# A change to a kernel

A Trainium2 kernel in raw Bass. Each change is traced through the code before it is run; then its result is given, and at the end why.

## The inputs

From the reference program:

~~~python
D_MODEL = 1024
BATCH = 1
SEQ = 512
DEPTH = 1
CHUNK = 64
Q_BLOCK = 128
TOKEN_BLOCK = 128
EPS = 1e-6
SB_HEADS = 8
SB_HEAD_DIM = 64
SB_WIDTH = SB_HEADS * SB_HEAD_DIM
MLA_HEADS = 8
MLA_NOPE_DIM = 64
MLA_ROPE_DIM = 32
MLA_QK_DIM = MLA_NOPE_DIM + MLA_ROPE_DIM
MLA_V_DIM = 64
MLA_Q_RANK = 384
MLA_KV_RANK = 256
MLA_WIDTH = MLA_HEADS * MLA_V_DIM
ROPE_THETA = 10000.0
MIX_WIDTH = SB_WIDTH + MLA_WIDTH
IN_SPLITS = (SB_WIDTH, 2 * SB_WIDTH, 3 * SB_WIDTH,
             3 * SB_WIDTH + MLA_Q_RANK,
             3 * SB_WIDTH + MLA_Q_RANK + MLA_KV_RANK)
IN_PROJ_WIDTH = 3 * SB_WIDTH + MLA_Q_RANK + MLA_KV_RANK + MLA_ROPE_DIM
PEER_HEADS = 8
PEER_N_KEYS = 128
PEER_N_EXPERTS = PEER_N_KEYS * PEER_N_KEYS
PEER_KEY_DIM = 256
PEER_HALF_DIM = PEER_KEY_DIM // 2
PEER_TOPK = 16
HEAD_DIM = 64
N_HEADS = D_MODEL // HEAD_DIM
ML_HEADS = N_HEADS // 4
FOX_HEADS = (N_HEADS - ML_HEADS) // 2
MOBA_HEADS = N_HEADS - ML_HEADS - FOX_HEADS
FOX_W = FOX_HEADS * HEAD_DIM
def setup_inputs(seed=0):
    out = dict(first_inputs(seed))
    for name, value in second_inputs(seed + 1).items():
        if name != "x":
            out[name + "_2"] = value
    return out
def setup_inputs(seed=0):
    import zlib
    import numpy as np
    out = dict(_drawn_inputs(seed))
    spreads = {}
    factors = {'attn_norm': 2.718,
     'cq_norm': 5.819,
     'ckv_norm': 3.772,
     'q_norm': 5.11,
     'k_norm': 5.144,
     'sb_out_norm': 5.322,
     'mla_out_norm': 5.332,
     'ffn_norm': 8.0,
     'peer_w_q': 5.248,
     'peer_sub_keys': 5.24,
     'peer_u': 5.77,
     'peer_v': 5.215,
     'b_ada_2': 7.261,
     'norm1_g_2': 8.0,
     'norm2_g_2': 22.819,
     'fox_f_bias_2': 25.389,
     'fox_q_g_2': 23.049,
     'fox_k_g_2': 25.532,
     'ml_conv_b_2': 64.0,
     'ml_i_bias_2': 64.0,
     'ml_f_bias_2': 43.493,
     'ml_h_g_2': 64.0,
     'moba_q_g_2': 24.601,
     'moba_k_g_2': 22.799,
     'ml_conv_w_2': 6.075}
    for name, (base, spread) in spreads.items():
        noise = np.random.default_rng([zlib.crc32(name.encode()), seed]).standard_normal(out[name].shape)
        drawn = base * np.exp(spread * noise) if base else spread * noise
        out[name] = __import__('jax').numpy.asarray(drawn.astype(out[name].dtype))
    for name, factor in factors.items():
        out[name] = (out[name] * factor).astype(out[name].dtype)
    return out
~~~

## The kernel

This version passes the check below. Parts that the changes do not touch are left out, as marked.

~~~python
from contextlib import ExitStack
import math
import numpy as np
import concourse.bass as bass
import concourse.mybir as mybir
F32 = mybir.dt.float32
F32R = mybir.dt.float32r
BF16 = mybir.dt.bfloat16
I32 = mybir.dt.int32
U32 = mybir.dt.uint32
ALU = mybir.AluOpType
ACT = mybir.ActivationFunctionType
AX = mybir.AxisListType.X
ds = bass.ds
P = 128
T = 512
TB = T // P
D = 1024
# ... lines 19 to 21 left out
SB_H, HD = 8, 64
SB_W = SB_H * HD
MLA_H, NOPE, ROPE, MLA_QK, MLA_V = 8, 64, 32, 96, 64
# ... lines 25 to 28 left out
PH, PK, PN, PD = 8, 16, 128, 128
ML_H, FOX_H, MOBA_H = 4, 6, 6
SM_H = FOX_H + MOBA_H
FOX_W, ML_W, MOBA_W = FOX_H * HD, ML_H * HD, MOBA_H * HD
# ... lines 33 to 43 left out
def program(nc, a, out):
    with ExitStack() as ctx:
        def sb(name, shape, dt=F32):
            return ctx.enter_context(nc.sbuf_tensor(name, shape, dt))
        def sb_twin(name, shape):
            offset = nc.sbuf_base
# ... lines 50 to 56 stand in the diff
        ident = sb("ident", [P, P])
# ... lines 58 to 68 left out
        GQ, GK = 2, 2 + SM_H
        gains = sb("gains", [P, GK + SM_H])
# ... lines 71 to 78 left out
        def view(start, *dims, of=None):
            n = math.prod(dims)
            assert start + n <= ARENA, (start, dims)
            ap = arena[:, start:start + n] if of is None else of[:, :]
            if len(dims) == 2:
                ap = ap.rearrange("p (a b) -> p a b", b=dims[1])
            if len(dims) == 3:
                ap = ap.rearrange("p (a b c) -> p a b c", b=dims[1], c=dims[2])
            return ap
# ... lines 88 to 122 left out
        def norm_T(tag, src, segments, dst, dstT, gain_cols=None, shift_cols=None, gain_row=None,
# ... lines 124 to 130 left out
            with nc.Block() as block:
# ... lines 132 to 140 left out
                def _(act):
# ... lines 142 to 152 left out
                    nc.scalar.activation(rstd[:, 0:ns, t], stat[:, 0:ns, t], ACT.Exp,
                                         scale=-0.5).then_inc(rstd_ready, 1)
# ... lines 155 to 210 left out
        def attention(tag, kind, heads, K, scratch, stage, q_gain, k_gain, v, dst, mask, kbias=None,
# ... lines 212 to 214 left out
            qT, kT = view(s0 + 768, 512), view(s0 + 1280, 512)
            probs = view(s0 + 1792, 2, 512)
            probsT = view(s0 + 2816, 2, 512)
# ... lines 218 to 220 left out
            q_ps, k_ps = psum[0], psum[1]
# ... lines 222 to 527 left out
        GT = 2 * P
        U_RING, V_RING, DIAG, Q_T, SC = 0, R * D, 2 * R * D, 2 * R * D + R * P, 2 * R * D + R * P + 2 * GT
        W_Q = SC + 2 * PH * 2 * PN
# ... lines 531 to 768 left out
        hT_flat = hT[:, :, :].rearrange("p k t -> p (k t)")
# ... lines 770 to 913 left out
        def after(engine, count, n):
            if n > 0:
                engine.wait_ge(count, n)
        (pads_zeroed, q_turned, k_turned, q_ready, k_ready, scored, logged, ready_for_exp, probs_ready, turned, turned_out,
         summed, stored) = attention_sems
        counts_from_zero(attention_sems)
# ... lines 920 to 931 stand in the diff
        peak, total, recip = sb("peak", [P, 2]), sb("total", [P, 2]), sb("recip", [P, 2])
        def unit_of(p, u):
            tb = 2 * p.group + u % 2
# ... lines 935 to 939 left out
        def head_due(p, slot, lead):
            at = slot + lead
            n = at // (2 * p.gap)
            return n + p.group * UNITS // 2 if at % (2 * p.gap) == 0 and 0 <= n < UNITS // 2 else None
        def head_bufs(p, head):
# ... lines 945 to 962 stand in the diff
            ins.then_inc(k_turned, 1)
        def copy_q(p, act, head):
            kind, h, n, qT, _ = head_bufs(p, head)
            K = MLA_QK if kind else HD
            act.wait_ge(pads_zeroed, p.group + 1)
            act.wait_ge(q_turned, head + 1)
            after(act, scored, 2 * (head - n) + 2)
            nc.scalar.activation(qT[0:K, :], p.q_ps[0:K, 0:GT], ACT.Copy,
                                 scale=gains[0:K, 0:1] if kind else float(HD) ** -0.5).then_inc(q_ready, 1)
        def copy_k(p, dve, head):
            kind, h, n, _, kT = head_bufs(p, head)
            K = MLA_QK if kind else HD
            dve.wait_ge(pads_zeroed, p.group + 1)
            dve.wait_ge(k_turned, head + 1)
# ... lines 977 to 982 left out
        def score(p, pe, u):
            kind, h, tb, n = unit_of(p, u)
            _, _, _, qT, kT = head_bufs(p, u // 2)
# ... lines 986 to 1005 left out
        def before_exp(p, dve, u):
# ... lines 1007 to 1021 left out
            nc.vector.tensor_tensor(p.work1[:, 0:n], s, p.work1[:, 0:n], ALU.subtract).then_inc(ready_for_exp, 1)
        def exponents(p, act, u):
            kind, h, tb, n = unit_of(p, u)
            act.wait_ge(ready_for_exp, u + 1)
            after(act, turned, u)
            if kind:
                after(act, stored, u - 1)
                nc.scalar.activation(p.probs[:, 0:n], p.s_ps[u % len(p.s_ps)][:, 0:n], ACT.Exp, bias=peak[:, u % 2:u % 2 + 1],
                                     accum_out=total[:, u % 2:u % 2 + 1]).then_inc(probs_ready, 1)
            else:
                nc.scalar.activation(p.probs[:, 0:n], p.work1[:, 0:n], ACT.Exp).then_inc(probs_ready, 1)
        def turn_probs(p, pe, u):
# ... lines 1034 to 1039 stand in the diff
        def copy_probs(p, engine, copy, u):
            kind, h, tb, n = unit_of(p, u)
            engine.wait_ge(turned, u + 1)
            after(engine, summed, u)
            copy(p.probsT[:, 0:n], p.t_ps[:, 0:n]).then_inc(turned_out, 1)
        def sum_values(p, pe, u):
# ... lines 1046 to 1052 stand in the diff
                ins = nc.tensor.matmul(p.o_ps, p.probsT[:, j * P:(j + 1) * P], v, start=(j == 0), stop=(j == tb))
            ins.then_inc(summed, 1)
        def store_out(p, dve, u):
            kind, h, tb, n = unit_of(p, u)
            dve.wait_ge(summed, u + 1)
            if kind:
# ... lines 1059 to 1061 left out
                nc.vector.tensor_scalar(rows[:, tb, SB_W + h * HD:SB_W + (h + 1) * HD], p.o_ps, r, None,
                                        ALU.mult).then_inc(stored, 1)
            else:
                nc.vector.tensor_copy(rows[:, tb, h * HD:(h + 1) * HD], p.o_ps).then_inc(stored, 1)
        hT_of = [hT_flat[:, g * KD * GT:(g + 1) * KD * GT].rearrange("p (k t) -> p k t", t=GT) for g in range(2)]
        att_a = att_places(0, 2, (0, 1, 2, 3, 4, 5, 6, 7),
                           [view(W_Q + i * GT, GT) for i in range(2)], [view(W_Q + 512 + i * GT, GT) for i in range(2)],
                           [view(W_Q + 1024 + i * GT, GT) for i in range(2)], [view(W_Q + 1536 + i * GT, GT) for i in range(2)],
# ... lines 1070 to 1076 stand in the diff
        A_SLOTS = range(-3, 2 * UNITS + 8)
        with nc.Block() as block:
# ... lines 1079 to 1086 left out
            def _(pe):
                for slot in A_SLOTS:
                    if (u := due(att_a, slot, 6)) is not None:
                        sum_values(att_a, pe, u)
                    if (u := due(att_a, slot, 4)) is not None:
                        turn_probs(att_a, pe, u)
# ... lines 1093 to 1099 stand in the diff
                for slot in A_SLOTS:
                    if (u := due(att_a, slot, 3)) is not None:
                        exponents(att_a, act, u)
                    if (u := due(att_a, slot, 1)) is not None:
# ... lines 1104 to 1118 left out
        w_q = view(W_Q, KD, 2 * PD)
        w_q_loaded, q_summed, q_copied = sem("w_q_loaded"), sem("q_summed"), sem("q_copied")
        sc_summed, sc_copied = sem("sc_summed"), sem("sc_copied")
# ... lines 1122 to 1194 left out
        q_T = view(Q_T, 2, GT)
        sc = view(SC, 2, PH, 2 * PN)
# ... lines 1197 to 1216 left out
        u_in = [sem(f"u_in{i}") for i in range(R)]
# ... lines 1218 to 1224 stand in the diff
        w_o_b_loaded = sem("w_o_b_loaded")
        B_TBS = range(2, 4)
        B0 = 4
        BE = B0 + att_b.gap * UNITS + 4
# ... lines 1229 to 1233 left out
        def dve_count(n):
# ... lines 1235 to 1270 stand in the diff
        X2, Y2 = PROJ_SB + 7680, PROJ_SB + 10752
        proj2_of = [view(PROJ_SB, 2, 3 * SM_W), view(12288, 2, 3 * SM_W)]
        mvo_of = [view(PROJ_SB + 4608, 2, 2 * ML_W), view(16896, 2, 2 * ML_W)]
        conv_k = view(PROJ_SB + 5632, 2, T)
# ... lines 1275 to 1280 left out
        late = hT_flat[:, 2048:4096]
# ... lines 1282 to 1300 left out
        TILES_2 = [(MV0, ML_W), (MO0, ML_W), (0, 384), (BQ0, 384), (384, 384), (BQ0 + 384, 384), (768, 384), (BQ0 + 768, 384),
# ... lines 1302 to 1313 left out
        w_2_loaded, in2_summed, in2_copied = [sem("w_2_even"), sem("w_2_odd")], sem("in2_summed"), sem("in2_copied")
# ... lines 1315 to 1318 left out
        g2_turned, cols_ready = sem("g2_turned"), sem("cols_ready")
# ... lines 1320 to 1325 left out
        def load_w_2(sync, t):
            if t == 8:
                sync.wait_ge(gates_zeroed, 1)
                for c0, n, at in ((FF0, FOX_H, 0), (MF0, ML_H, MF), (MI0, ML_H, NG + MF)):
                    sync.dma_start(w_g_a[:, :, at:at + n], w_in_2[:, :, c0:c0 + n]).then_inc(w_2_loaded[0], 16)
                sync.dma_start(w_mq_a, w_in_2[:, :, MQK0:MQK0 + ML_W]).then_inc(w_2_loaded[0], 16)
                return
            after(sync, in2_summed, t - 1)
            c0, n = TILES_2[t]
            sync.dma_start(tile_2(t), w_in_2[:, :, c0:c0 + n]).then_inc(w_2_loaded[t % 2], 16)
# ... lines 1336 to 1408 left out
        def gates_turn(pe, g, ps):
            r = slice(MF, MF + ML_H)
            pe.wait_ge(g2_floor, g + 1)
            for i, rows_of in enumerate((gate_of[g].top, gate_of[g].floor)):
                for b in range(2):
                    ins = nc.tensor.transpose(ps[:, (2 * i + b) * ML_H:(2 * i + b + 1) * ML_H],
                                              rows_of[r, (2 * g + b) * P:(2 * g + b + 1) * P], ident[r, r])
            ins.then_inc(g2_turned, 1)
        def gates_cols(dve, g, ps):
            dve.wait_ge(g2_turned, g + 1)
            nc.vector.tensor_copy(ml_cols.rearrange("p i b h -> p (i b h)"), ps[:, 0:4 * ML_H]).then_inc(cols_ready, 1)
# ... lines 1420 to 1422 left out
        def conv_sum(dve, g, j):
            src, o = conv_in_of[g], conv_out_of[g][:, j, :]
# ... lines 1425 to 1478 left out
        def o2_copy(act, g, k):
            act.wait_ge(y2_turned, KD * g + k + 1)
            nc.scalar.copy(hT_of[g][:, k, :], psum[4 + k % 4][:, 0:GT]).then_inc(y2_copied, 1)
# ... lines 1482 to 1487 left out
        def o2_add(dve, g, b, banks):
# ... lines 1489 to 1491 left out
            for half in range(2):
                c = slice(half * 512, (half + 1) * 512)
                nc.vector.tensor_tensor(rows[:, tb, c], banks[half][:, :], gate_row[:, c], ALU.mult)
            dve.drain()
# ... lines 1496 to 1503 stand in the diff
            p.U0, p.E0, p.H0, p.L0 = (2 + g) * UNITS, 2 * UNITS + 2 * SM_H * g, UNITS + SM_H * g, UNITS + 2 * ML_H * g
            return p
        def due2(p, slot, stage):
            at = slot - p.offsets[stage]
            return at // p.gap if at % p.gap == 0 and 0 <= at // p.gap < UNITS else None
        def head2_due(p, slot, lead):
            at = slot + lead
            return at // (2 * p.gap) if at % (2 * p.gap) == 0 and 0 <= at // (2 * p.gap) < SM_H else None
        def unit2(p, u):
            tb = 2 * p.g + u % 2
            return u // 2, tb, (tb + 1) * P, u // 2 >= SM_H
        def turn_head2(p, pe, h):
            if h == 0:
                pe.wait_ge(r2_scaled, 2 * p.g + 2)
            pe.wait_ge(q_ready, p.H0 + h)
            pe.wait_ge(k_ready, p.H0 + h)
            for b in range(2):
                ins = nc.tensor.transpose(p.q_ps[0:HD, b * P:(b + 1) * P], proj2_of[p.g][:, b, h * HD:(h + 1) * HD], ident[:, :])
            ins.then_inc(q_turned, 1)
            for tb in range(2 * p.g + 2):
                ins = nc.tensor.transpose(p.k_ps[0:HD, tb * P:(tb + 1) * P],
# ... lines 1525 to 1539 stand in the diff
            t = slice(u % 2 * P, u % 2 * P + P)
            if u >= 2:
                if unit2(p, u - 2)[3]:
# ... lines 1543 to 1549 stand in the diff
                    pe.wait_ge(g2_done, p.g + 1)
                nc.tensor.matmul(s, conv_q_of[p.g][r, j, t], conv_k[r, j, 0:n], start=True, stop=True)
                o, m = p.decay_ps[u % 2][:, 0:n], MF + h - SM_H
                nc.tensor.matmul(o, ident[MF:MF + ML_H, m:m + 1].to_broadcast([ML_H, P]), gate_of[p.g].bias[MF:MF + ML_H, 0:n],
                                 start=True, stop=False)
            else:
                o = s
                pe.wait_ge(q_ready, p.H0 + h + 1)
                pe.wait_ge(k_ready, p.H0 + h + 1)
                if p.rows_in_k:
                    if h == 0:
                        pe.wait_ge(row_moved, 16 * SM_H)
# ... lines 1562 to 1599 left out
        def turn_probs2(p, pe, u):
            h, tb, n, ml = unit2(p, u)
            if ml:
                pe.wait_ge(ready_for_exp, p.U0 + u + 1)
            else:
                pe.wait_ge(probs_ready, p.E0 + u + 1)
            pe.wait_ge(turned_out, p.U0 + u)
# ... lines 1607 to 1609 left out
        def copy_probs2(p, engine, copy, u):
            h, tb, n, ml = unit2(p, u)
            engine.wait_ge(turned, p.U0 + u + 1)
            engine.wait_ge(summed, p.U0 + u)
            copy(p.probsT[:, 0:n], p.t_ps[:, 0:n]).then_inc(turned_out, 1)
        def sum_values2(p, pe, u):
# ... lines 1616 to 1625 stand in the diff
            r, t = recip2[:, u % 4:u % 4 + 1], total2[:, u % 4:u % 4 + 1]
            dve.wait_ge(summed, p.U0 + u + 1)
            if ml:
                nc.vector.scalar_tensor_tensor(out=r, in0=t, scalar=-1.0, in1=ml_cols[:, 1, u % 2, h - SM_H:h - SM_H + 1],
                                               op0=ALU.mult, op1=ALU.max)
                dve.drain()
                nc.vector.tensor_tensor(t, t, r, ALU.max)
# ... lines 1633 to 1642 stand in the diff
        U2 = I0 + 85
        Y0 = U2 + 3 * UNITS + 6
        O2_0 = Y0 + 10
# ... lines 1646 to 1651 stand in the diff
                if k == 0:
                    pe.wait_ge(b_normed, 8)
# ... lines 1654 to 1681 left out
                                           start=(kk == 0), stop=(kk == KD - 1))
# ... lines 1683 to 1703 stand in the diff
            if O2_0 <= slot < O2_0 + 2 * KD:
# ... lines 1705 to 1709 left out
        def block2_act(act, slot):
# ... lines 1711 to 1760 left out
            if (u := due2(att2_a, slot - U2, 3)) is not None:
                exponents2(att2_a, act, u)
            if (u := due2(att2_a, slot - U2, 1)) is not None:
# ... lines 1764 to 1769 stand in the diff
                gate_rms(act, 0)
            if Y0 + 1 <= slot < Y0 + 1 + KD:
                o2_copy(act, 0, slot - Y0 - 1)
        def block2_dve(dve, slot):
            if slot == 2:
                dve.wait_ge(b_squared, 8)
                nc.vector.tensor_scalar(stat[:, 0, 0:2], stat[:, 0, 0:2], 1.0 / D, EPS, ALU.mult, ALU.add).then_inc(b_mean, 1)
            if slot in (4, 5):
                b = slot - 4
                dve.wait_ge(b_rstd, 3)
                nc.vector.tensor_scalar(rows[:, b, :], x[:, b, :], rstd[:, 0, b:b + 1], None, ALU.mult).then_inc(b_normed, 1)
# ... lines 1781 to 1788 left out
            if slot == I0 + 7 * KD:
                dve.wait_ge(in2_summed, 7)
                nc.vector.memset(w_g_a, 0.0).then_inc(gates_zeroed, 1)
                dve.wait_ge(sc_copied, 2 * PH)
# ... lines 1793 to 1796 left out
                gates_add(dve, 0, psum[4])
# ... lines 1798 to 1804 stand in the diff
                conv_sum(dve, 0, slot - G0 - 8)
            if slot == G0 + 13:
                nc.vector.tensor_copy(conv_tail, conv_in_of[0][:, :, GT:])
            if (u := due2(att2_a, slot - U2, 7)) is not None:
# ... lines 1809 to 1816 stand in the diff
                gate_apply(dve, 0, ml_gain_a)
# ... lines 1818 to 1822 left out
        with nc.Block() as block:
            @block.sync
            def _(sync):
                for Q in range(1, PH + 1):
                    load_w_q(sync, Q)
                sync.wait_ge(stored, 2 * UNITS)
                for i, (k0, k1) in enumerate(((0, 6), (6, 8))):
                    sync.dma_start(w_o_b[i], w_o_all[:, k0:k1, :]).then_inc(w_o_b_loaded, 16)
                for Q in range(PH + 1, 2 * PH):
                    load_w_q(sync, Q)
                    if Q == PH + 2:
                        sync.wait_ge(o1_added, 4)
                        for name, col0, n, r0 in GATE_BIAS:
# ... lines 1836 to 1844 stand in the diff
                    load_w_out_a(sync, i)
            @block.gpsimd
            def _(pool):
# ... lines 1848 to 1854 left out
                for i in range(STEPS + 1):
                    for j in range(PK):
                        if i == 2 * PH + 5 and j == 0:
                            pool.wait_ge(q_copied, 2 * PH)
                            pool.wait_ge(sc_summed, 2 * PH)
# ... lines 1860 to 1875 left out
            def _(pe):
# ... lines 1877 to 1888 left out
                def in_background(slot):
                    if (u := due(att_b, slot, 6)) is not None:
                        sum_values(att_b, pe, u)
                    if (u := due(att_b, slot, 4)) is not None:
                        turn_probs(att_b, pe, u)
# ... lines 1894 to 1900 stand in the diff
                        n = slot - O1_0
# ... lines 1902 to 1909 left out
                            turn_h(k)
# ... lines 1911 to 1916 stand in the diff
                                                  ident[:, :])
                    ins.then_inc(b_turned, 1)
                def turn_h(k):
                    if k == 0:
                        pe.wait_ge(b_normed, 6)
# ... lines 1922 to 1927 left out
                for Q in range(3):
                    for c in range(2):
# ... lines 1930 to 1943 stand in the diff
            def _(act):
# ... lines 1945 to 1952 left out
                def spread(s, j):
# ... lines 1954 to 1958 left out
                    nc.scalar.activation(diag[:, m % R, :], ident[:, :], ACT.Copy,
                                         scale=coef[:, s % 2, j:j + 1]).then_inc(diag_ready, 1)
                def in_background(slot):
# ... lines 1962 to 1981 left out
                    if BE + 5 <= slot < BE + 5 + KD:
                        k = slot - BE - 5
                        act.wait_ge(b_turned, k + 1)
                        nc.scalar.activation(hT_of[1][:, k, :], psum[4 + k % 4][:, 0:GT], ACT.Copy,
                                             scale=col("sb_out_norm", k)).then_inc(b_copied, 1)
# ... lines 1987 to 1991 left out
                    if slot == N4_0 + 2:
# ... lines 1993 to 1995 left out
                        nc.scalar.activation(rstd[:, 0, 2:4], stat[:, 0, 2:4], ACT.Exp, scale=-0.5).then_inc(b_rstd, 1)
                    if N4_0 + 5 <= slot < N4_0 + 5 + KD // 2:
# ... lines 1998 to 2012 stand in the diff
                            if j not in DVE_J:
# ... lines 2014 to 2023 stand in the diff
            def _(dve):
# ... lines 2025 to 2075 left out
                    nc.vector.tensor_scalar(share[:, s % TB, :], best_exp, best_sum, None, ALU.mult).then_inc(chosen, 1)
                    dve.drain()
# ... lines 2078 to 2087 stand in the diff
                    after(dve, diag_ready, pe_count((s - 1) * PK))
                    nc.vector.tensor_tensor(coef[:, s % 2, :], gelu, share[:, s % TB, :], ALU.mult).then_inc(coef_ready, 1)
                def add_value(s, j):
# ... lines 2091 to 2093 left out
                    nc.vector.scalar_tensor_tensor(out=x[:, tb, :], in0=v_ring[:, n % R, :], scalar=coef[:, s % 2, j:j + 1],
                                                   in1=x[:, tb, :], op0=ALU.mult, op1=ALU.add).then_inc(v_taken, 1)
                def add(tb):
                    dve.wait_ge(v_used, pe_count((tb + 1) * PH * PK))
# ... lines 2098 to 2102 left out
                def in_background(slot):
                    if (u := due(att_b, slot, 7)) is not None:
# ... lines 2105 to 2111 stand in the diff
                        for s in range(2):
                            nc.vector.tensor_scalar(stat[:, s, 2:4], stat[:, s, 2:4], 1.0 / SB_W, EPS, ALU.mult,
                                                    ALU.add).then_inc(b_mean, 1)
                    if slot in (BE + 3, BE + 4):
                        tb = 2 + slot - BE - 3
                        dve.wait_ge(b_rstd, 1)
                        for s, c0 in enumerate((0, SB_W)):
                            o = rows[:, tb, c0:c0 + 512]
                            nc.vector.tensor_scalar(o, o, rstd[:, s, tb:tb + 1], None, ALU.mult).then_inc(b_normed, 1)
# ... lines 2121 to 2128 left out
                    if slot in (N4_0 + 3, N4_0 + 4):
                        tb = 2 + slot - N4_0 - 3
                        dve.wait_ge(b_rstd, 2)
                        nc.vector.scalar_tensor_tensor(out=rows[:, tb, :], in0=x[:, tb, :], scalar=rstd[:, 0, tb:tb + 1],
                                                       in1=ffn_gain[:, :], op0=ALU.mult, op1=ALU.mult).then_inc(b_normed, 1)
# ... lines 2134 to 2139 left out
                for i in range(STEPS + 1):
                    s = i + AHEAD
                    for j in range(PK):
# ... lines 2143 to 2146 left out
                        if i >= 1 and j == 0:
# ... lines 2148 to 2154 stand in the diff
                                choose_half(s, j // 2)
# ... lines 2156 to 2209 left out
        with nc.Block() as block:
# ... lines 2211 to 2269 left out
            def _(dve):
# ... lines 2271 to 2276 left out
                for i in range(S0):
# ... lines 2278 to 2290 left out
                    if i == 8:
# ... lines 2292 to 2300 stand in the diff
        with nc.Block() as block:
# ... lines 2302 to 2336 left out
            def _(dve):
                gates_cols(dve, 1, psum[3])
                for slot in B_SLOTS:
                    if (u := due2(att2_b, slot, 7)) is not None:
                        store_out2(att2_b, dve, u)
                    if (u := due2(att2_b, slot, 5)) is not None:
                        copy_probs2(att2_b, dve, nc.vector.tensor_copy, u)
# ... lines 2344 to 2350 stand in the diff
                def row_tile(k):
# ... lines 2352 to 2551 left out
~~~

## The check

Each version is built for the chip and then run in the instruction-level simulator with its race detector on. The run must end, and the outputs must be finite and agree with the reference within bounds. A version can fail by a data race, a semaphore race, a deadlock, NaN or inf, wrong values, a read of memory that it has not written, or a refusal by the build. The simulator fills memory that was never written with NaN and refuses most reads of bytes that still belong to an earlier tile.

## Change 1, to the kernel above

~~~diff
--- before.py
+++ after.py
@@ -50,7 +50,10 @@
             return sb(name, shape), nc.alloc_sbuf_tensor_at(name + "_r", shape, F32R, offset=offset)
         def sem(name):
             return ctx.enter_context(nc.semaphore(name))
-        psum = [ctx.enter_context(nc.psum_tensor(f"bank{i}", [P, 512], F32)) for i in range(8)]
+        psum = [ctx.enter_context(nc.psum_tensor(f"bank{i}", [P, 512], F32)) for i in range(2)]
+        h_ps = ctx.enter_context(nc.psum_tensor("h_ps", [P, D], F32))
+        psum += [h_ps[:, 0:512], h_ps[:, 512:1024]]
+        psum += [ctx.enter_context(nc.psum_tensor(f"bank{i}", [P, 512], F32)) for i in range(4, 8)]
         x = sb("x", [P, TB, D])
         rows, rows_r = sb_twin("rows", [P, TB, D])
         hT, hT_r = sb_twin("hT", [P, KD, T])
@@ -920,12 +923,12 @@
         UNITS = 4 * SB_H
         class Att:
             pass
-        def att_places(group, gap, offsets, sb_kT, mla_kT, sb_qT, mla_qT, s_ps, t_ps, o_ps, k_ps, q_ps, scratch, q_beside_o):
+        def att_places(group, gap, offsets, sb_kT, mla_kT, sb_qT, mla_qT, s_ps, t_ps, o_ps, k_ps, q_ps, scratch, shared):
             p = Att()
             p.group, p.gap, p.offsets = group, gap, offsets
             p.n_max = 2 * P * (group + 1)
             p.kT, p.qT = (sb_kT, mla_kT), (sb_qT, mla_qT)
-            p.q_beside_o = q_beside_o
+            p.shared = shared
             p.s_ps, p.t_ps, p.o_ps, p.k_ps, p.q_ps = s_ps, t_ps, o_ps, k_ps, q_ps
             p.work0, p.work1, p.probs, p.probsT = (scratch[:, i * p.n_max:(i + 1) * p.n_max] for i in range(4))
             return p
@@ -945,18 +948,23 @@
             kind, h = head // SB_H % 2, head % SB_H
             n = len(p.kT[kind])
             return kind, h, n, p.qT[kind][head % n], p.kT[kind][head % n]
-        def turn_head(p, pe, head):
+        def turn_q(p, pe, head):
             kind, h, _, _, _ = head_bufs(p, head)
             K = MLA_QK if kind else HD
-            if p.q_beside_o:
+            if p.shared:
                 after(pe, stored, 2 * head - 2)
             after(pe, q_ready, head)
-            after(pe, k_ready, head)
             for i in range(2):
                 tb = 2 * p.group + i
                 src = q_up[:, tb, h * K:(h + 1) * K] if kind else proj_sb[:, tb, h * K:(h + 1) * K]
                 ins = nc.tensor.transpose(p.q_ps[0:K, i * P:(i + 1) * P], src, ident[:, :])
             ins.then_inc(q_turned, 1)
+        def turn_k(p, pe, head):
+            kind, h, _, _, _ = head_bufs(p, head)
+            K = MLA_QK if kind else HD
+            after(pe, k_ready, head)
+            if p.shared:
+                after(pe, turned_out, 2 * head - 1)
             for tb in range(2 * p.group + 2):
                 src = k_full[:, tb, h * K:(h + 1) * K] if kind else proj_sb[:, tb, SB_W + h * K:SB_W + (h + 1) * K]
                 ins = nc.tensor.transpose(p.k_ps[0:K, tb * P:(tb + 1) * P], src, ident[:, :])
@@ -1034,6 +1042,8 @@
             kind, h, tb, n = unit_of(p, u)
             pe.wait_ge(probs_ready, u + 1)
             after(pe, turned_out, u)
+            if p.shared and (u + 1) // 2 + 1 <= UNITS:
+                pe.wait_ge(k_ready, (u + 1) // 2 + 1)
             for j in range(tb + 1):
                 ins = nc.tensor.transpose(p.t_ps[:, j * P:(j + 1) * P], p.probs[:, j * P:(j + 1) * P], ident[:, :])
             ins.then_inc(turned, 1)
@@ -1046,7 +1056,7 @@
             kind, h, tb, n = unit_of(p, u)
             pe.wait_ge(turned_out, u + 1)
             after(pe, stored, u)
-            if p.q_beside_o and u // 2 + 2 <= UNITS:
+            if p.shared and u // 2 + 2 <= UNITS:
                 pe.wait_ge(q_ready, u // 2 + 2)
             for j in range(tb + 1):
                 v = v_all[:, j, h * HD:(h + 1) * HD] if kind else proj_sb[:, j, 2 * SB_W + h * HD:2 * SB_W + (h + 1) * HD]
@@ -1070,7 +1080,7 @@
                            psum[0:2], psum[2], psum[3][:, 0:HD], psum[4], psum[5], hT_flat[:, 2048:4096], False)
         att_b = att_places(1, 4, (0, 1, 2, 3, 4, 5, 6, 7),
                            [view(Q_UP, 512)], [view(Q_UP + 512, 512)], [view(Q_UP + 1024, GT)], [view(Q_UP + 1280, GT)],
-                           psum[4:5], psum[5], psum[7][:, GT:GT + HD], psum[6], psum[7], hT_flat[:, 2048:4096], True)
+                           psum[4:5], psum[5], psum[7][:, GT:GT + HD], psum[5], psum[7], hT_flat[:, 2048:4096], True)
         w_o_all = a["w_o"][0].rearrange("(k p) n -> p k n", p=P)
         w_o_a = [view(SC, 4, D), view(0, 4, D)]
         w_o_loaded = sem("w_o_loaded")
@@ -1093,7 +1103,8 @@
                     if (u := due(att_a, slot, 0)) is not None:
                         score(att_a, pe, u)
                     if (head := head_due(att_a, slot, 3)) is not None:
-                        turn_head(att_a, pe, head)
+                        turn_q(att_a, pe, head)
+                        turn_k(att_a, pe, head)
             @block.scalar
             def _(act):
                 act.preload_act_table_set("natural_log_exp_and_others")
@@ -1218,7 +1229,7 @@
         v_in = [sem(f"v_in{i}") for i in range(R)]
         u_used, v_used, pre_ready, gelu_ready = sem("u_used"), sem("v_used"), sem("pre_ready"), sem("gelu_ready")
         coef_ready, diag_ready, y_added = sem("coef_ready"), sem("diag_ready"), sem("y_added")
-        v_taken = sem("v_taken")
+        v_taken, h_placed = sem("v_taken"), sem("h_placed")
         b_squared, b_mean, b_rstd, b_normed, b_turned, b_copied = norm_sems
         counts_from_zero(norm_sems)
         w_o_b = [view(PROJ_SB, 6, D), view(K_FULL, 2, D)]
@@ -1235,36 +1246,38 @@
             return n // PK * len(DVE_J) + sum(j < n % PK for j in DVE_J)
         def pe_count(n):
             return n - dve_count(n)
+        qs_ps = psum[6]
         def query_due(i):
             if i < PH - 3:
-                return i + 3
-            return i - 13 + PH if 0 <= i - 13 < PH else None
+                return [(i + 3, 1)]
+            if 12 <= i < 16:
+                return [(PH + 2 * (i - 12), 0), (PH + 2 * (i - 12) + 1, 8)]
+            return []
         def query(pe, Q, c):
             pe.wait_ge(w_q_loaded, 16 * Q + 16)
-            after(pe, q_copied, Q)
+            after(pe, sc_copied, Q)
             if Q == PH and c == 0:
                 pe.wait_ge(b_copied, 2 * KD)
             for k in range(KD):
-                ins = nc.tensor.matmul(psum[2][:, c * GT:(c + 1) * GT], w_q[:, k, c * PD:(c + 1) * PD],
+                ins = nc.tensor.matmul(qs_ps[:, c * GT:(c + 1) * GT], w_q[:, k, c * PD:(c + 1) * PD],
                                        hT_of[Q // PH][:, k, :], start=(k == 0), stop=(k == KD - 1))
             ins.then_inc(q_summed, 1)
         def copy_query(act, Q):
             act.wait_ge(q_summed, 2 * Q + 2)
             after(act, sc_summed, Q)
-            nc.scalar.copy(q_T.rearrange("p c t -> p (c t)"), psum[2][:, :]).then_inc(q_copied, 1)
+            nc.scalar.copy(q_T.rearrange("p c t -> p (c t)"), qs_ps[:, :]).then_inc(q_copied, 1)
         def half_scores(pe, Q):
             pe.wait_ge(q_copied, Q + 1)
-            after(pe, sc_copied, Q)
             for i in range(2):
                 for c in range(2):
-                    ins = nc.tensor.matmul(psum[3][:, (2 * i + c) * PN:(2 * i + c + 1) * PN], q_T[:, c, i * P:(i + 1) * P],
+                    ins = nc.tensor.matmul(qs_ps[:, (2 * i + c) * PN:(2 * i + c + 1) * PN], q_T[:, c, i * P:(i + 1) * P],
                                            keysT[:, Q % PH + c * PH, :], start=True, stop=True)
             ins.then_inc(sc_summed, 1)
         def copy_scores(act, Q):
             act.wait_ge(sc_summed, Q + 1)
             if Q >= PH:
                 act.wait_ge(chosen, Q + 1)
-            nc.scalar.copy(sc[:, :, Q % PH, :], psum[3][:, :].rearrange("p (i n) -> p i n", i=2)).then_inc(sc_copied, 1)
+            nc.scalar.copy(sc[:, :, Q % PH, :], qs_ps[:, :].rearrange("p (i n) -> p i n", i=2)).then_inc(sc_copied, 1)
         C0 = 17 * PK + 3
         SM_QK = 2 * SM_W
         NG = 36
@@ -1496,8 +1509,10 @@
             nc.vector.tensor_tensor(x[:, tb, :], x[:, tb, :], rows[:, tb, :], ALU.add).then_inc(o2_added, 1)
         class Att2:
             pass
-        def att2_places(g, gap, offsets, q_lead, s_ps, decay_ps, t_ps, o_ps, k_ps, q_ps, qT, kT, probs, probsT, work0, rows_in_k):
+        def att2_places(g, gap, offsets, q_lead, s_ps, decay_ps, t_ps, o_ps, k_ps, q_ps, qT, kT, probs, probsT, work0, rows_in_k,
+                        o_beside_s):
             p = Att2()
+            p.o_beside_s = o_beside_s
             p.g, p.gap, p.offsets, p.q_lead, p.n_max = g, gap, offsets, q_lead, GT * (g + 1)
             p.s_ps, p.decay_ps, p.t_ps, p.o_ps, p.k_ps, p.q_ps = s_ps, decay_ps, t_ps, o_ps, k_ps, q_ps
             p.qT, p.kT, p.probs, p.probsT, p.work0, p.rows_in_k = qT, kT, probs, probsT, work0, rows_in_k
@@ -1525,15 +1540,18 @@
                                           proj2_of[tb // 2][:, tb % 2, SM_W + h * HD:SM_W + (h + 1) * HD], ident[:, :])
             ins.then_inc(k_turned, 1)
         def copy_q2(p, act, h):
-            act.wait_ge(q_turned, p.H0 + h + 1)
+            act.wait_ge(k_turned if p.o_beside_s else q_turned, p.H0 + h + 1)
             act.wait_ge(scored, p.U0 + 2 * (h - len(p.qT)) + 2 if h >= len(p.qT) else p.U0)
             nc.scalar.activation(p.qT[h % len(p.qT)][0:HD, :], p.q_ps[0:HD, 0:GT], ACT.Copy,
                                  scale=gains[0:HD, GQ + h:GQ + h + 1]).then_inc(q_ready, 1)
-        def copy_k2(p, dve, h):
-            dve.wait_ge(k_turned, p.H0 + h + 1)
-            dve.wait_ge(scored, p.U0 + 2 * (h - len(p.kT)) + 2 if h >= len(p.kT) else p.U0)
-            nc.vector.tensor_scalar(p.kT[h % len(p.kT)][0:HD, :], p.k_ps[0:HD, 0:p.n_max], gains[0:HD, GK + h:GK + h + 1], None,
-                                    ALU.mult).then_inc(k_ready, 1)
+        def copy_k2(p, engine, scaled, h):
+            engine.wait_ge(k_turned, p.H0 + h + 1)
+            engine.wait_ge(scored, p.U0 + 2 * (h - len(p.kT)) + 2 if h >= len(p.kT) else p.U0)
+            scaled(p.kT[h % len(p.kT)][0:HD, :], p.k_ps[0:HD, 0:p.n_max], gains[0:HD, GK + h:GK + h + 1]).then_inc(k_ready, 1)
+        def scaled_dve(out, src, gain):
+            return nc.vector.tensor_scalar(out, src, gain, None, ALU.mult)
+        def scaled_act(out, src, gain):
+            return nc.scalar.activation(out, src, ACT.Copy, scale=gain)
         def score2(p, pe, u):
             h, tb, n, ml = unit2(p, u)
             s = p.s_ps[u % 2][:, 0:n]
@@ -1543,7 +1561,11 @@
                     pe.wait_ge(ready_for_exp, p.U0 + u - 1)
                 else:
                     pe.wait_ge(probs_ready, p.E0 + u - 1)
+            if p.o_beside_s and u >= 3:
+                pe.wait_ge(stored, p.U0 + u - 2)
             if ml:
+                if p.o_beside_s and u > 2 * SM_H:
+                    pe.wait_ge(logged, p.L0 + u - 2 * SM_H)
                 j, r = (h - SM_H) // 2, slice((h - SM_H) % 2 * HD, (h - SM_H) % 2 * HD + HD)
                 if h == SM_H:
                     pe.wait_ge(conv_ready, p.g + 1)
@@ -1616,10 +1638,15 @@
             h, tb, n, ml = unit2(p, u)
             pe.wait_ge(turned_out, p.U0 + u + 1)
             pe.wait_ge(stored, p.U0 + u)
+            if p.o_beside_s and u + 1 < UNITS:
+                if unit2(p, u + 1)[3]:
+                    pe.wait_ge(ready_for_exp, p.U0 + u + 2)
+                else:
+                    pe.wait_ge(probs_ready, p.E0 + u + 2)
             for j in range(tb + 1):
                 v = (mvo_of[j // 2][:, j % 2, (h - SM_H) * HD:(h - SM_H + 1) * HD] if ml else
                      proj2_of[j // 2][:, j % 2, SM_QK + h * HD:SM_QK + (h + 1) * HD])
-                ins = nc.tensor.matmul(p.o_ps, p.probsT[:, j * P:(j + 1) * P], v, start=(j == 0), stop=(j == tb))
+                ins = nc.tensor.matmul(p.o_ps[u % 2], p.probsT[:, j * P:(j + 1) * P], v, start=(j == 0), stop=(j == tb))
             ins.then_inc(summed, 1)
         def store_out2(p, dve, u):
             h, tb, n, ml = unit2(p, u)
@@ -1633,10 +1660,11 @@
                 dve.drain()
             nc.vector.reciprocal(r, t)
             dve.drain()
-            nc.vector.tensor_scalar(rows[:, tb, h * HD:(h + 1) * HD], p.o_ps, r, None, ALU.mult).then_inc(stored, 1)
-        att2_a = att2_places(0, 3, (0, 1, 2, 3, 4, 5, 6, 7), 2, [psum[4], psum[2]], [psum[4][:, GT:], psum[2][:, GT:]], psum[5],
-                             psum[3][:, 0:HD], psum[6], psum[7], [late[:, 1024:1280]], [late[:, 1280:1536]],
-                             [late[:, 256:512], late[:, 512:768]], late[:, 768:1024], late[:, 0:256], False)
+            nc.vector.tensor_scalar(rows[:, tb, h * HD:(h + 1) * HD], p.o_ps[u % 2], r, None, ALU.mult).then_inc(stored, 1)
+        att2_a = att2_places(0, 3, (0, 1, 2, 3, 4, 5, 7, 8), 2, psum[4:6], [psum[7]] * 2, psum[6],
+                             [psum[5][:, GT:GT + HD], psum[4][:, GT:GT + HD]], psum[7][:, GT:], psum[7],
+                             [late[:, 1024:1280]], [late[:, 1280:1536]],
+                             [late[:, 256:512], late[:, 512:768]], late[:, 768:1024], late[:, 0:256], False, True)
         I0 = 15
         G0 = I0 + 72
         R0 = I0 + 49
@@ -1646,6 +1674,7 @@
         def block2_pe(pe, slot):
             if slot == 1:
                 pe.wait_ge(b_copied, 2 * KD)
+                pe.wait_ge(sc_copied, 2 * PH)
                 gate_rows(pe, G1)
             if 6 <= slot < 6 + KD:
                 k = slot - 6
@@ -1683,21 +1712,18 @@
             if 0 <= t < 10 and k == KD - 1:
                 ins.then_inc(in2_summed, 1)
             if slot == G0 + 4:
-                pe.wait_ge(sc_copied, 2 * PH)
-                gates_turn(pe, 0, psum[3])
+                pe.wait_ge(in2_copied, 8)
+                gates_turn(pe, 0, psum[7])
             if (u := due2(att2_a, slot - U2, 6)) is not None:
-                if u == 0:
-                    pe.wait_ge(cols_ready, 1)
                 sum_values2(att2_a, pe, u)
             if (u := due2(att2_a, slot - U2, 4)) is not None:
                 turn_probs2(att2_a, pe, u)
             if (u := due2(att2_a, slot - U2, 0)) is not None:
-                if u == 1:
-                    pe.wait_ge(q_copied, 2 * PH)
                 score2(att2_a, pe, u)
             if (h := head2_due(att2_a, slot - U2, 4)) is not None:
                 if h == 0:
                     pe.wait_ge(in2_copied, 10)
+                    pe.wait_ge(cols_ready, 1)
                 turn_head2(att2_a, pe, h)
             if Y0 <= slot < Y0 + KD:
                 o2_turn(pe, 0, slot - Y0)
@@ -1764,6 +1790,7 @@
                 exp_decay2(att2_a, act, u)
             if (h := head2_due(att2_a, slot - U2, 2)) is not None:
                 copy_q2(att2_a, act, h)
+                copy_k2(att2_a, act, scaled_act, h)
             if slot == Y0:
                 gate_square(act, 0)
             if slot == Y0 + 2:
@@ -1798,7 +1825,7 @@
             if slot == G0 + 2:
                 gates_sum(dve, 0)
             if slot == G0 + 5:
-                gates_cols(dve, 0, psum[3])
+                gates_cols(dve, 0, psum[7])
             if slot in (G0 + 3, G0 + 4):
                 conv_sum(dve, 0, slot - G0 - 3)
             if slot in (G0 + 10, G0 + 11):
@@ -1809,8 +1836,6 @@
                 store_out2(att2_a, dve, u)
             if (u := due2(att2_a, slot - U2, 2)) is not None:
                 before_exp2(att2_a, dve, u)
-            if (h := head2_due(att2_a, slot - U2, 2)) is not None:
-                copy_k2(att2_a, dve, h)
             if slot == Y0 + 1:
                 gate_reduce(dve, 0)
             if slot == Y0 + 3:
@@ -1836,9 +1861,7 @@
                             sync.dma_start(gate_bias[r0:r0 + n, col0:col0 + 1], a[name].rearrange("o n -> n o")).then_inc(bias_loaded, 16)
                         for t in range(2):
                             load_w_2(sync, t)
-                    if Q == 2 * PH - 2:
-                        load_w_2(sync, 2)
-                for t in range(3, len(TILES_2)):
+                for t in range(2, len(TILES_2)):
                     load_w_2(sync, t)
                 sync.dma_start(ml_gain_a, a["ml_h_g_2"].to_broadcast([P, ML_W])).then_inc(ml_gain_loaded, 16)
                 for i in range(3):
@@ -1894,7 +1917,9 @@
                     if (u := due(att_b, slot, 0)) is not None:
                         score(att_b, pe, u)
                     if (head := head_due(att_b, slot, 4)) is not None:
-                        turn_head(att_b, pe, head)
+                        turn_q(att_b, pe, head)
+                    if (head := head_due(att_b, slot, 2)) is not None:
+                        turn_k(att_b, pe, head)
                     if BE + 5 <= slot < BE + 5 + KD:
                         turn_mixed(slot - BE - 5)
                     if O1_0 <= slot < O1_0 + 2 * KD:
@@ -1911,6 +1936,7 @@
                 def turn_mixed(k):
                     if k == 0:
                         pe.wait_ge(b_normed, 4)
+                        pe.wait_ge(sc_copied, PH)
                     after(pe, b_copied, k - 3)
                     for i, tb in enumerate(B_TBS):
                         ins = nc.tensor.transpose(psum[4 + k % 4][:, i * P:(i + 1) * P], rows[:, tb, k * P:(k + 1) * P],
@@ -1930,14 +1956,14 @@
                         query(pe, Q, c)
                     half_scores(pe, Q)
                 for i in range(STEPS + 1):
-                    Q = query_due(i)
                     for j in range(PK):
                         if i >= 1 and j not in DVE_J:
                             values(i - 1, j)
-                        if Q is not None and j in (1, 4):
-                            query(pe, Q, j // 4)
-                        if Q is not None and j == 7:
-                            half_scores(pe, Q)
+                        for Q, j0 in query_due(i):
+                            if j in (j0, j0 + 3):
+                                query(pe, Q, (j - j0) // 3)
+                            if j == j0 + 5:
+                                half_scores(pe, Q)
                         in_background(i * PK + j - B0)
                         block2_pe(pe, i * PK + j - C0)
             @block.scalar
@@ -1998,15 +2024,25 @@
                         for k in range(2 * (slot - N4_0 - 5), 2 * (slot - N4_0 - 5) + 2):
                             act.wait_ge(b_turned, KD + k + 1)
                             nc.scalar.copy(hT_of[1][:, k, :], psum[4 + k % 4][:, 0:GT]).then_inc(b_copied, 1)
+                def place_h(tb):
+                    after(act, u_used, tb * PH * PK)
+                    if tb >= 2:
+                        act.wait_ge(b_normed, tb + 4)
+                    for half in range(2):
+                        c = slice(half * 512, (half + 1) * 512)
+                        ins = nc.scalar.copy(h_ps[:, c], rows[:, tb, c])
+                    ins.then_inc(h_placed, 1)
                 act.preload_act_table_set("natural_log_exp_and_others")
+                place_h(0)
                 for Q in range(3):
                     copy_query(act, Q)
                     copy_scores(act, Q)
                     if Q < AHEAD:
                         share_exp(Q)
                 for i in range(STEPS + 1):
-                    Q = query_due(i)
                     for j in range(PK):
+                        if i % PH == 0 and j == 0 and 1 <= i // PH < TB:
+                            place_h(i // PH)
                         if i >= 1:
                             if j == 0:
                                 gelus(i - 1)
@@ -2014,10 +2050,11 @@
                                 spread(i - 1, j)
                         if i + AHEAD < STEPS and j == 5:
                             share_exp(i + AHEAD)
-                        if Q is not None and j == 5:
-                            copy_query(act, Q)
-                        if Q is not None and j == 8:
-                            copy_scores(act, Q)
+                        for Q, j0 in query_due(i):
+                            if j == j0 + 4:
+                                copy_query(act, Q)
+                            if j == j0 + 6:
+                                copy_scores(act, Q)
                         in_background(i * PK + j - B0)
                         block2_act(act, i * PK + j - C0)
             @block.vector
@@ -2078,10 +2115,10 @@
                 def dot(s, j):
                     n, tb = s * PK + j, s // PH
                     dve.wait_ge(u_in[n % R], 16 * (n // R) + 16)
-                    if tb == 2 and s % PH == 0 and j == 0:
-                        dve.wait_ge(b_normed, 6)
+                    if s % PH == 0 and j == 0:
+                        dve.wait_ge(h_placed, tb + 1)
                     nc.vector.scalar_tensor_tensor(out=u_ring[:, n % R, :], in0=u_ring[:, n % R, :], scalar=1.0,
-                                                   in1=rows[:, tb, :], op0=ALU.mult, op1=ALU.mult,
+                                                   in1=h_ps[:, :], op0=ALU.mult, op1=ALU.mult,
                                                    accum_out=pre[:, s % 2, j:j + 1]).then_inc(u_used, 1)
                 def weigh(s):
                     dve.wait_ge(gelu_ready, s + 1)
@@ -2105,7 +2142,7 @@
                         store_out(att_b, dve, u)
                     if (u := due(att_b, slot, 2)) is not None:
                         before_exp(att_b, dve, u)
-                    if (head := head_due(att_b, slot, 3)) is not None:
+                    if (head := head_due(att_b, slot, 1)) is not None:
                         copy_k(att_b, dve, head)
                     if slot == BE + 2:
                         dve.wait_ge(b_squared, 4)
@@ -2148,7 +2185,7 @@
                             weigh(i - 1)
                         if i >= 1 and j in DVE_J:
                             add_value(i - 1, j)
-                        if i >= PH + 1 and i % PH == 1 and j == 2:
+                        if i >= PH + 1 and i % PH == 1 and j == 0:
                             add(i // PH - 1)
                         if s < STEPS:
                             if j in (0, 2):
@@ -2292,9 +2329,9 @@
                         rms_reduce(dve, 1, 1)
                 for b in range(2):
                     rms_scale(dve, 1, b)
-        att2_b = att2_places(1, 2, (0, 1, 2, 3, 4, 5, 6, 7), 2, psum[0:2], psum[6:8], psum[2], psum[3][:, 0:HD], psum[4], psum[5],
+        att2_b = att2_places(1, 2, (0, 1, 2, 3, 4, 5, 6, 7), 2, psum[0:2], psum[6:8], psum[2], [psum[3][:, 0:HD]] * 2, psum[4], psum[5],
                              [qT_b[:, i, :] for i in range(2)], [kT_b[:, h, :] for h in range(SM_H)],
-                             [view(6144 + i * T, T) for i in range(2)], view(6144 + 2 * T, T), view(6144 + 3 * T, T), True)
+                             [view(6144 + i * T, T) for i in range(2)], view(6144 + 2 * T, T), view(6144 + 3 * T, T), True, False)
         w_out_b = [view(X2, 6, D), view(9216, 2, D)]
         ml_gain_b = view(9216 + 2 * D, ML_W)
         B_SLOTS = range(-4, 2 * UNITS + 8)
@@ -2344,7 +2381,7 @@
                     if (u := due2(att2_b, slot, 2)) is not None:
                         before_exp2(att2_b, dve, u)
                     if (h := head2_due(att2_b, slot, 2)) is not None:
-                        copy_k2(att2_b, dve, h)
+                        copy_k2(att2_b, dve, scaled_dve, h)
         with nc.Block() as block:
             @block.tensor
             def _(pe):
~~~

### Trace

1. Hunks in order.
 - PSUM: banks 2 and 3 become one `h_ps` [P, 1024]; `psum[2]`, `psum[3]` become its slices.
 - `att_places`: `q_beside_o` becomes `shared`. `turn_head` splits into `turn_q` and `turn_k`, with new waits on `turned_out` and `k_ready`. `att_b` moves `k_ps` from bank 6 to bank 5, beside `t_ps`.
 - Queries and scores move from banks 2/3 to `qs_ps` = bank 6, with a new schedule.
 - `att2_a`: scores in banks 4/5, o in the upper halves of banks 5/4, decay, q and k in bank 7, t in bank 6. K copies move to ScalarE. Offsets 6, 7 become 7, 8.
 - Gate turn goes to bank 7. Load `w_2` tile 2 is issued later.
 - `place_h` copies `rows[:, tb]` into `h_ps`; `dot` reads `h_ps`. `add` moves from j=2 to j=0.
 - `att2_b` keeps its banks, with a doubled `o_ps` list.

2. PSUM slices. `psum[2]` is now an AP `h_ps[:, 0:512]`, where it was a tensor handle. Later uses such as `psum[4][:, GT:]` and `psum[3][:, 0:HD]` index both forms. `psum[2]` passed whole as `t_ps` is used as `p.t_ps[:, 0:n]`, and `psum[4 + k % 4][:, ...]` is unaffected. Space: 2 + 2 + 4 banks is 8, and bank order is preserved. An access to `h_ps[:, :]` spans two banks in one VectorE read. The Trainium skill (Advanced Engine Details) says that trn2 can read several PSUM banks with a single instruction, so the operand is legal. `dot` has one PSUM input (`h_ps`) and one SBUF input (`u_ring`), within the limit of one PSUM tensor input.

3. `place_h` order. `place_h(0)` comes first on ScalarE with `after(act, u_used, 0)`, which is no wait. It reads `rows[:, 0, :]`, made in an earlier block. It writes banks 2 and 3, which no query now uses. The two copies are on one engine and the second carries the increment; ScalarE is strict FIFO. For tb=1, i=8: `u_used` >= 128. Dots run ahead by AHEAD steps: s = i + AHEAD. At i=8 the dots of step 8+AHEAD would be due, but `dot` at s=8 waits `h_placed` >= 2. Is there a cycle? The dot for s=8 is issued at i = 8 − AHEAD on VectorE, while `place_h(1)` sits at i=8 on ScalarE.

4. That needs working by hand. `AHEAD` is in left-out lines; `if Q < AHEAD: share_exp(Q)` runs inside `for Q in range(3)`, and `share_exp(i + AHEAD)` follows. VectorE lines in the loop: `s = i + AHEAD`, `choose_half(s, ...)` for j in (0, 2). Whether dots use s = i + AHEAD or i is hidden. `weigh(i - 1)` and `gelus(i - 1)` at step i need the dots of step i−1, so dots of step i at iteration i fit, with `choose` ahead. `range(STEPS + 1)` and `values(i - 1, j)` agree with dot(i, j). `pre[:, s % 2]` and `gelus(i - 1)` at j=0 of step i also fit dots at i. With that, at i=8, j=0, ScalarE does `place_h(1)` before `gelus(7)`, waiting `u_used` >= 128, which dots 0 to 127 deliver by i=7. VectorE's dot(8, 0) waits for `h_placed` 2. No cycle on this side.

5. `weigh(i - 1)` at i=8 on VectorE precedes or follows dot(8,0)? It waits `gelu_ready`, from ScalarE after `place_h(1)`, and `place_h` depends only on `u_used` 128. So either order is live. For tb=2: `b_normed` >= 6 at i=16, for tb=3 `b_normed` >= 7 at i=24.

6. `b_normed` counts. The att_b norm gives 4 increments (2 slots × 2 segments), and then N4_0+3 and N4_0+4 give the 5th and 6th. Block 2's slots 4 and 5 give the 7th and 8th; `gates` wait `b_normed, 8`. For tb=3, `act.wait_ge(b_normed, 7)` is therefore asked at i=24, j=0. `tb + 4` gives 6 for tb=2 and 7 for tb=3. Block 2 slot = i·16 + j − C0, and C0 = 17·16+3 = 275. Slot 4 is position 279, i=17, j=7. At i=24 the position is 384, well past it. But slot 4's work waits `b_rstd, 3`, whose ScalarE producer is in the same slots, near position 277–278, before 384. The wait is met, without a cycle.

7. Is the right data there for tb=2, 3? `place_h(2)`, for the dots of tb=2, reads `rows[:, 2]` after N4_0 norm writes: the 5th increment is tb=2 and the 6th is tb=3. At tb=2, waiting 6 covers both. For tb=3 the 7 covers too. Does block 2 overwrite `rows[:, 2]`/`rows[:, 3]` before `place_h(3)`? Slots 4, 5 write `rows[:, 0]` and `rows[:, 1]`; `store_out2(att2_a)` has tb = u % 2, so 0 and 1. Rows 3 is safe until the next block. `rows[:, 0:2]` are read by `place_h(0)` and `(1)`: their overwrite by VectorE at position 279 follows dot(8,0), which waited `h_placed` 2. Ordered.

8. `add` moves to j=0: at i=17 j=0, position 272, `add(1)` waits `v_used >= pe_count(256)`. Values of steps 8–15 are issued at i=9 to 16 by `values(i-1)`. All precede i=17 on TensorE. `weigh(16)` at i=17 j=0 stands earlier in VectorE's order, and its `diag_ready` wait is `pe_count((s-1)*PK)` = pe_count(240)-like, for the steps before s−1. Is TensorE blocked on anything from after `add(1)`? TensorE at i=16 waits for i=16 items. `values` needing bank space for tb=2 at i=17 comes after, and would wait `y_added`, so the earlier `add` helps only. No cycle.

9. `query_due` schedule. i=0..4: Q = 3..7, j0=1: query at j=1, 4; half_scores j=6; ScalarE copy_query at j=5, copy_scores at j=7. i=12..15: Q=8,9 / 10,11 / 12,13 / 14,15, with j0 = 0 and 8: query at 0, 3 (8, 11), scores at 5 (13), copies at 4 and 6 (12 and 14). All 16 Q are covered once, in order, `[Q]` 0–2 in the prologue.

10. Bank 6 sequencing. query(Q) waits `sc_copied` >= Q, so the scores of Q−1 have left the bank. The c=1 half writes the same bank after c=0, on one engine. copy_query waits `q_summed` 2Q+2. half_scores waits `q_copied` Q+1, so it overwrites after the copy. copy_scores waits `sc_summed` Q+1. The bank is fully ordered among queries.

11. copy_scores for Q >= 8 waits `chosen` >= Q+1. `chosen` for s is made by VectorE at i = s − AHEAD, since `s = i + AHEAD`. With AHEAD at most 3 (the prologue runs Q to 2, and `Q < AHEAD` skips some or none). Q=8 needs chosen 9, where s=8 comes at i = 8−AHEAD, before i=12. Q=15: chosen 16, s=15 at i=15−AHEAD, at most 14 if AHEAD >= 1. Copy of Q=15 is at i=15, j=14. Met.
 Need in the other direction: choice of step s=16+ needs the scores of group 1. `sc[:, :, Q%PH, :]` holds both token blocks i=0,1 of a group, and steps 0–7 use tb=0 and 8–15 tb=1, each with head s%8. So s=8..15 use Q=0..7, and s=16 needs Q=8. s=16 arrives at i=14 for AHEAD 2; Q=8 is copied at i=12, Q=9 at i=12, Q=10, 11 at i=13. s=23 at i=21 needs Q=15 at i=15. Fine. But copying Q=8 needs chosen 9 by i=12, fine.

12. Does the query at i=12 find `b_copied >= 2*KD`=16? BE = B0 + 4·32 + 4 = 136 in units of background slot, plus `in_background(i*PK + j - B0)`. So BE's position is 136 + 4 = 140 (i=8, j=12). The first KD copies come at BE+5..BE+12, position 145–152. O1 and N4_0 follow in left-out lines: norm at N4_0+5.. four slots. The old schedule ran group 1's first query at i=13, `i - 13 + PH`, j=1. Now Q=8 at i=12, j=0, position 192, background slot 188. `in_background` is called after queries in each j on TensorE. O1_0 follows BE+13 = 149 with 2·KD = 16 matmul slots, up to about 165–168; N4_0 then near 170, with +9 near 180. Exact values are left out; the query at 192 lies after background slot 187. On these estimates the N4 copies (N4_0+5 to +8) lie before 188, but the constants are unseen.

13. Bank 6 against the rest of the background. att_b runs on 4, 5, 7. After BE, `turn_mixed` uses `psum[4 + k % 4]`, bank 6 at k=2, 6; it waits `sc_copied, PH` at k=0: scores 0–7, copied at i=4. Ordered. `turn_h` uses 4..7 too, with `b_copied` as consumer; query Q=8 waits `b_copied` 16, after every bank-6 copy of that. O1 matmuls use banks in left-out lines; their VectorE reads precede N4's norm, which feeds `b_copied`. Ordered transitively.

14. Block 2 against queries 8–15. Position 275 is i=17 for block 2 slot 0; the last query copy is at i=15 j=14. Slot 1 waits `sc_copied, 16` on TensorE. Other block 2 users of bank 6 follow on TensorE. ScalarE's reads and writes come after its own copies. `w_q` loads: Q=15's arrival needs only `q_summed`; the removal of `load_w_2` at Q=14 leaves `load_w_2(2)` in the later loop. `after(sync, in2_summed, t-1)` at t=2 waits 1, which occurs in block 2. Was tile 2's old place before Q=15's load? It waited `in2_summed` 1 at Q=14 then; with queries 14 and 15 now at i=15, before block 2, that would deadlock, so moving it is needed. `load_w_2(0)` and `(1)` at Q=10 wait `o1_added, 4`, background before the query at i=12; Q=11 waits behind it. Fine.

15. att_b bank 5, k and t share. Slots, gap 4: score u at 4u, exp 4u+3, turn 4u+4, copy_probs 4u+5, sum 4u+6, store 4u+7. Head h: turn_q at 8h−4, turn_k at 8h−2, copy_k at 8h−1. Group offset: att_b units start at n + 32, counts absolute. For head h, u=2h: turn_k waits `turned_out` 2h−1, i.e. through unit 2h−2, copied at 8h−3, before 8h−2. Then turn_probs(2h−1) at 8h waits `k_ready` (2h)//2+1 = h+1, copy_k at 8h−1. At u even, u=2h: (2h+1)//2+1 = h+1, already met. Ordered both ways. At same-slot order: turn_k precedes at 8h−2, alone.
 `UNITS` bound: total heads of both groups = 32 = UNITS, so last h=31, `<= UNITS` holds. First att_b head, h=16: turned_out 31 belongs to att_a; the block change covers it.

16. Who copies k_ready in order for score(u=2h) at 8h: copy_k at 8h−1 waits k_turned. kT single buffer: copy_k must wait `scored` 2h, which unit 2h−1 scored at 8h−4 supplies. q_ps: turn_q at 8h−4 waits `stored` 2h−2: unit 2h−3 is stored at 4(2h−3)+7 = 8h−5. sum_values(2h−2) at 8h−2 waits q_ready `u//2+2` = h+1. copy_q on ScalarE follows at its unseen lead, formerly after turn_q at lead 4. It depends on q_turned and scored 2h (8h−4, score before turn_q). Live when the lead is 3 or lower; sum at 8h−2 only blocks TensorE, and copy_q needs nothing later. copy_q's lead is hidden; if 3, slot 8h−3.

17. VectorE order in a slot: store versus copy_k at 8h−1. Store of unit 2h−2 is at 4(2h−2)+7 = 8h−1, issued first; it waits `summed`, 8h−2. TensorE slot 8h−2 has sum(2h−2), score none, turn_k. turn_k follows sum, fine.

18. att2_a, gap 3: score 3u, exp 3u+3, turn 3u+4, copy 3u+5, sum 3u+7, store 3u+8. o_ps[u%2]: u even in bank 5, u odd in bank 4; scores u even in bank 4, odd in bank 5. So o(u) lies beside s(u+1). score2(u+1)'s s in that bank is read until probs of u+1 (3u+6). sum(u) at 3u+7 waits probs or ready of u+1. Next score in that bank is u+3, at 3u+9, waits `stored` U0+u+1: `u>=3: stored, U0+u-2` with u→u+3 gives u+1. So unit u stored, at 3u+8. Ordered. And sum(u) waits `stored` U0+u.

19. For ml units the score bank read ends at `ready_for_exp`. Deadlock check: sum(u) at slot 3u+7 needs ready_for_exp of u+1, made by VectorE before_exp2 at 3u+5, and decay exp by ScalarE. Score(u+2) at 3u+6 precedes it on TensorE, fine. probs of u+1 at ScalarE slot 3u+6 precede. For softmax units, exponents2's buffers: probs has two, needing `turned` of u−2 at 3u−2. Live.

20. Bank 7: decay in [:, 0:n], q in 0:GT, k in GT:. Decay rows only from u >= 24 (SM_H=12 heads). Does decay matmul for u=24 at slot 72 overlap copies of q/k for head 11 (slots 6·11−2 = 64)? score2 of unit 22 waited q_ready, k_ready. Ordered. Decay double buffer is now one: score2(u>24) waits `logged, L0 + u − 24`, i.e. previous decay read. `logged`'s producer is in left-out lines (exp_decay2 at ScalarE offset 1: slot 3u+1), named by L0 = UNITS + 2·ML_H·g, consistent with one per ml unit. At u=25 the wait is L0+1, fine if logged is incremented by the last reader of decay. VectorE's `before_exp2` may read decay for a running max at offset 2; it is unseen. Offset 2 of u=24 is slot 74, before score 25 at 75, but not ordered by `logged` if VectorE reads the bank after. The name `logged` in the first attention is a Ln step; for ml the decay bias exp is exp_decay2, L0 counts two per ML head, matching 8 units per group. Without the lines this stays a hidden point.

21. q and k beside each other: turn_head2 writes q transposes then increments q_turned, continues with k. copy_q2 now waits `k_turned` so ScalarE does not read bank 7 while TensorE writes. copy_k2 follows on ScalarE, FIFO. The next turn waits q_ready and k_ready. k_ps is `psum[7][:, GT:]`, read 0:n_max = 256. Good. ScalarE activation with a [P,1] scale is legal; output kT slice and gains partitions 0:HD match.

22. Slot of copy_k2 on ScalarE: head lead 2, slot 6h−2. turn_head2 at 6h−4. kT is one buffer: copy waits scored 2h, i.e. unit 2h−1 at 6h−3. TensorE slot 6h−3 precedes 6h−2. score2(2h−1) on TensorE waits probs 2h−3. ScalarE order: exponents2 of u at 3u+3. Live. Score of 2h−1 (slot 6h−3) lies after turn_head2(h) at 6h−4 and needs nothing of head h. Live.

23. t in bank 6, gates in bank 7: gates_turn waits `in2_copied, 8`; in2 tiles use unseen banks. G0+4 = I0+76; tile t is summed at I0+8t+7, so tile 8 finishes at I0+71 and tile 9 at I0+79. Tile 9 thus is being accumulated at G0+4, in a bank by parity or mod 4. turn_head2 h=0 waits in2_copied 10 and cols_ready 1. If tile 9 lay in bank 7, gates_turn would overlap its accumulation; tile 9's start flag clears on the same quadrant. With banks `4 + t % 4`, tile 9 is bank 5 and tile 7 is bank 7, matching the wait 8 (tiles 0–7 copied). That number fits. `gates_add(dve, 0, psum[4])` also fits tile 8 in bank 4.

24. cols_ready: moved from sum u=0 to turn_head2 h=0, slot U2−4 = I0+81, gates_cols at G0+5 = I0+77. Met. ml_cols is thus made before any use. Removed wait `q_copied` for bank 2 use: att2_a no longer uses bank 2; `sc_copied` moved to slot 1.

25. End: U2 + 3·UNITS + 6 = Y0. UNITS here = 32; last unit 31: sum at 3·31+7 = 100, store at 101; Y0 = U2+102. o2_turn starts after. gate_square on ScalarE at Y0 reads rows after its own `stored` wait (unseen). o2 banks 4–7: o2_turn k in banks 4 + k%4 = bank 4 holding o of unit 31; gating follows stored. Bounded by the rms chain.

26. Does anything else write banks 2 and 3 while `h_ps` is live, to the last dot at i=31? `values` accumulate y in two banks, presumably 0 and 1. o2_add takes `banks`, unseen in block2_dve. If `o2` uses banks 2, 3, it comes at O2_0 = Y0+10 = I0+85+102+10 = 212, position 487, i=30. The dots of i=30 and 31 (positions to 511) would still read `h_ps`. The O2 body (lines after `if O2_0 <= slot`) is hidden; the hunk there shows no alteration. Formerly banks 2/3 held att2_a's scores and o, so O2 could have used any of 2–7. This is a real open place; `o2_copy` uses 4–7 and `b_turned` kin too, so O2 with 2·KD slots and two halves likely used banks from 4–7.

27. Weighing. Every printed hand-over checked closes: bank 5 by `k_ready`/`turned_out`, bank 6 by `sc_copied`/`q_copied`, banks 4/5 by `stored` and `probs_ready`, banks 2/3 by `u_used`/`h_placed`. The riskiest new access is `in1=h_ps[:, :]` in `dot`, closed by `dve.wait_ge(h_placed, tb + 1)` with `place_h` held by `u_used`. Open risks are hidden: O2's banks, and the last reader of the decay tile in bank 7. The forecast is a pass, with a bank race as the likeliest failure.

Verdict before the run: it passes the check (chance of passing: 66 in 100).

### Result

The version passed the check. It also gave the right result on a Trainium2 chip.

## Why change 1 passed

A near version failed with a data race:

~~~text
PsumBankConflict: PSUM bank conflict (core 0): Activation READ(bank7) and the earlier PE WRITE(bank7) both use PSUM bank 7, partitions 0-31, and nothing orders them: the earlier instruction is PE instruction #2535 and engine Activation is only synchronized with PE instructions through #2533.
Prior Instruction I-9913 :  PE Matmult out=[dt.float32@bank7_set+384:[[512, 64], [1, 128]]] in=[dt.float32@ident_set:[[128, 128], [1, 128]], dt.float32@arena_set+26572:[[38000, 128], [1, 64]]] start_tensor_calc=True stop_tensor_calc=True is_transpose=True tile_size=(128, 64) tile_position=(0, 0)  update:S[att_k_turned]++1
[cut]
~~~

From that version to this one:

~~~diff
--- before.py
+++ after.py
@@ -1541,5 +1541,5 @@
             ins.then_inc(k_turned, 1)
         def copy_q2(p, act, h):
-            act.wait_ge(q_turned, p.H0 + h + 1)
+            act.wait_ge(k_turned if p.o_beside_s else q_turned, p.H0 + h + 1)
             act.wait_ge(scored, p.U0 + 2 * (h - len(p.qT)) + 2 if h >= len(p.qT) else p.U0)
             nc.scalar.activation(p.qT[h % len(p.qT)][0:HD, :], p.q_ps[0:HD, 0:GT], ACT.Copy,
@@ -2186,5 +2186,5 @@
                         if i >= 1 and j in DVE_J:
                             add_value(i - 1, j)
-                        if i >= PH + 1 and i % PH == 1 and j == 2:
+                        if i >= PH + 1 and i % PH == 1 and j == 0:
                             add(i // PH - 1)
                         if s < STEPS:
~~~

The weakest place is bank 7 in `att2_a`, which now holds both `p.q_ps` and `p.k_ps` (`psum[7][:, GT:]`). `turn_head2` writes two q transposes, increments `q_turned`, then writes two k transposes and increments `k_turned`. Different columns do not separate them: the PSUM page says that any two engines on one bank and quadrant collide, at disjoint columns too. `act.wait_ge(k_turned if p.o_beside_s else q_turned, p.H0 + h + 1)` holds ScalarE's q copy until the k half is written. `copy_k2` with `scaled_act` follows on ScalarE, and the next `turn_head2` waits for `q_ready` and `k_ready`.

The near version waited on `q_turned`. Its message fits that line: Activation reads bank 7, synchronized only through PE #2533, while PE #2535 writes `bank7_set+384` and updates `att_k_turned`. Column 384 is GT + P, the second k transpose; #2533 is then likely the second q transpose. The message as shown does not print the reading instruction, but the repair points to `copy_q2`: of the two lines that differ, only its wait guards a ScalarE read of bank 7, while the other moves `add`, which is VectorE work. The rule comes from the message and the PSUM page. The passing kernel before the change had k in bank 6 and q in bank 7, so `q_turned` sufficed there.

The trace in hindsight. Step 21 decided it: it gave the reason for the `k_turned` wait. Step 27 ranks `h_ps` as the riskiest access; the near run points at bank 7.

Step 3, "is issued at i = 8 − AHEAD", is false: a dot so early would hold VectorE for `place_h(1)` at i=8, while ScalarE needs VectorE first. Step 4 corrects it. Step 15, "alone", is false: `sum_values` of unit 2h−2 also falls at 8h−2, as step 17 says. Step 6, "`gates` wait `b_normed, 8`", misplaces that wait: `pe.wait_ge(b_normed, 8)` stands under `if k == 0:` at block 2's slot 6, and the printed waits before `gate_rows` at slot 1 are on `b_copied` and `sc_copied`; the counts of step 6 are not affected.

Steps 4, 11, 12, 16, 20, 23 and 26 rested on left-out lines or guesses. The pass settles that no unordered access arises there in this run, with O2's banks and the decay tile's last reader included; which banks O2 uses stays unprinted.

To carry over. When two PSUM tiles written by one TensorE sequence are moved into one bank and quadrant, check that a ScalarE or VectorE reader of the first waits for the last write to the bank, or that the later write waits for that reader, since disjoint columns do not separate the engines.
